# A change to a kernel

A Trainium2 kernel in Tile. Each change is traced through the code before it is run; then its result is given, and at the end why.

## The inputs

From the reference program:

~~~python
D_MODEL = 1024
BATCH = 1
SEQ = 512
DEPTH = 1
CHUNK = 64
N_HEADS = 16
N_KV_HEADS = 4
HEAD_DIM = 64
WINDOW = 128
WINDOW_CHUNKS = WINDOW // CHUNK
N_BUCKETS = 32
MAX_DISTANCE = 128
LRU_WIDTH = D_MODEL
LRU_BLOCKS = 16
LRU_BLOCK = LRU_WIDTH // LRU_BLOCKS
CONV_WIDTH = 4
LRU_C = 8.0
D_FF = 2816
RMS_EPS = 1e-6
Q_W = N_HEADS * HEAD_DIM
KV_W = N_KV_HEADS * HEAD_DIM
IN_W = Q_W + 2 * KV_W + 2 * LRU_WIDTH
N_BRANCHES = 2
NEG_INF = -1e30
kernel_name = "hybrid_rglru_swa_sink_macaron"
_drawn_inputs = setup_inputs
def setup_inputs(seed: int = 0) -> dict:
    key = jax.random.key(seed)
    ks = jax.random.split(key, 32)
    f32 = jnp.float32
    L, D = DEPTH, D_MODEL
    def nrm(k, shape, scale):
        return jax.random.normal(k, shape, f32) * scale
    def gain(k):
        return 1.0 + 0.05 * jax.random.normal(k, (L, D), f32)
    a0 = jax.random.uniform(ks[10], (L, LRU_WIDTH), f32, 0.9, 0.999)
    return {
        "x": jax.random.normal(ks[0], (BATCH, SEQ, D), f32),
        "ffn1_pre_g": gain(ks[1]),
        "ffn1_w1": nrm(ks[2], (L, D, D_FF), D ** -0.5),
        "ffn1_w3": nrm(ks[3], (L, D, D_FF), D ** -0.5),
        "ffn1_w2": nrm(ks[4], (L, D_FF, D), D_FF ** -0.5),
        "ffn1_post_g": gain(ks[5]),
        "mix_pre_g": gain(ks[6]),
        "w_in": nrm(ks[7], (L, D, IN_W), D ** -0.5),
        "conv_w": nrm(ks[8], (L, CONV_WIDTH, LRU_WIDTH), CONV_WIDTH ** -0.5),
        "conv_b": nrm(ks[9], (L, LRU_WIDTH), 0.02),
        "rg_a_w": nrm(ks[11], (L, LRU_BLOCKS, LRU_BLOCK, LRU_BLOCK), LRU_BLOCK ** -0.5),
        "rg_a_b": nrm(ks[12], (L, LRU_WIDTH), 0.1),
        "rg_x_w": nrm(ks[13], (L, LRU_BLOCKS, LRU_BLOCK, LRU_BLOCK), LRU_BLOCK ** -0.5),
        "rg_x_b": nrm(ks[14], (L, LRU_WIDTH), 0.1),
        "lru_lambda": jnp.log(a0) - jnp.log1p(-a0),
        "w_lru_out": nrm(ks[15], (L, LRU_WIDTH, D), LRU_WIDTH ** -0.5),
        "attn_sinks": nrm(ks[16], (L, N_HEADS), 0.5),
        "rel_bias": nrm(ks[17], (N_BUCKETS, N_HEADS), 0.5),
        "w_attn_out": nrm(ks[18], (L, Q_W, D), Q_W ** -0.5),
        "w_gate": nrm(ks[19], (L, D, N_BRANCHES * D), D ** -0.5),
        "b_gate": nrm(ks[20], (L, N_BRANCHES * D), 0.1),
        "w_o": nrm(ks[21], (L, D, D), D ** -0.5),
        "mix_post_g": gain(ks[22]),
        "ffn2_pre_g": gain(ks[23]),
        "ffn2_w1": nrm(ks[24], (L, D, D_FF), D ** -0.5),
        "ffn2_w3": nrm(ks[25], (L, D, D_FF), D ** -0.5),
        "ffn2_w2": nrm(ks[26], (L, D_FF, D), D_FF ** -0.5),
        "ffn2_post_g": gain(ks[27]),
    }
def setup_inputs(seed=0):
    import zlib
    import numpy as np
    out = dict(_drawn_inputs(seed))
    spreads = {}
    factors = {'rg_a_b': 3.773, 'attn_sinks': 8.0, 'ffn2_post_g': 3.935}
    for name, (base, spread) in spreads.items():
        noise = np.random.default_rng([zlib.crc32(name.encode()), seed]).standard_normal(out[name].shape)
        drawn = base * np.exp(spread * noise) if base else spread * noise
        out[name] = __import__('jax').numpy.asarray(drawn.astype(out[name].dtype))
    for name, factor in factors.items():
        out[name] = (out[name] * factor).astype(out[name].dtype)
    return out
~~~

## The kernel

This version passes the check below. Parts that the changes do not touch are left out, as marked.

~~~python
from contextlib import ExitStack
import numpy as np
import concourse.bass as bass
import concourse.tile as tile
from concourse import mybir
from concourse._compat import with_exitstack
from concourse.masks import make_identity
F32 = mybir.dt.float32
F32R = mybir.dt.float32r
AF = mybir.ActivationFunctionType
ALU = mybir.AluOpType
P = 128
SEQ = 512
D = 1024
KT = D // P
D_FF = 2816
FT = D_FF // P
NT = SEQ // P
N_HEADS = 16
N_KV = 4
# ... lines 21 to 40 left out
def hybrid_layer(ctx: ExitStack, tc: tile.TileContext, a: dict, out: bass.AP):
    nc = tc.nc
    act, dve, pool, pe, sp = nc.scalar, nc.vector, nc.gpsimd, nc.tensor, nc.sync
    cp = ctx.enter_context(tc.tile_pool(name="cp", bufs=1))
    sb = ctx.enter_context(tc.tile_pool(name="sb", bufs=NSLOT))
# ... lines 46 to 48 left out
    def slot(shape, dt=F32, name="s"):
        uid[0] += 1
        return sb.tile(shape, dt, tag="slot", name=f"{name}_{uid[0]}")
    def bank(name="ps"):
        uid[0] += 1
        return pp.tile([P, 512], F32, tag="ps", name=f"{name}_{uid[0]}")
    def small(w, name="m", bufs=4):
        uid[0] += 1
        return sm.tile([P, w], F32, tag=f"sm{w}", name=f"{name}_{uid[0]}", bufs={1: 11, 4: 12}.get(w, bufs))
    def f32(ap):
        return ap.bitcast(F32)
    ident = cp.tile([P, P], F32, name="ident")
    vec = cp.tile([P, V_N], F32, name="vec")
    chalf = cp.tile([P, KT], F32, name="chalf")
    cneg = cp.tile([P, KT], F32, name="cneg")
    bhalf = cp.tile([P, 4 * KT + 8], F32, name="bhalf")
    cp.tile([P, 192], F32, name="gap")
    uT = cp.tile([P, 2, KT, SEQ], F32R, name="uT")
    order = []
    def want(name, n):
# ... lines 69 to 74 stand in the diff
        for i in range(n, FT, 2):
# ... lines 76 to 83 stand in the diff
    order += [("xr", i) for i in range(8)]
    order += [("wg", i) for i in range(8)]
    order += [("wk", 0), ("wk", 1), ("wv", 0), ("wv", 1)]
    order += [("wq", 0), ("wq", 1)]
    order += [("xg", i) for i in range(8)]
    att_units = [("lru", 0), ("lru", 1), ("wq", 2), ("wq", 3), ("lru", 2), ("lru", 3), ("wq", 4), ("wq", 5)]
    att_units += [("lru", 4), ("lru", 5), ("lru", 6), ("wq", 6), ("wq", 7), ("lru", 7)]
    att_units += [("wg", i) for i in range(8, 16)]
    order += att_units
    order += [("wao", i) for i in range(8)]
    want("wo", 8)
    want_ffn("w1b", "w3b", NC2)
# ... lines 96 to 102 stand in the diff
            raws[k] = slot([P, D], name=f"raw_{nm}{i}")
            if k in apart:
                n = apart[k]
                src = a[nm][(i - n) * P : (i - n + 2) * P, n * 512 : n * 512 + 512]
                sp.dma_start(out=raws[k].rearrange("p (b c) -> p b c", b=2), in_=src.rearrange("(b p) c -> p b c", p=P))
            else:
                sp.dma_start(out=raws[k], in_=a[nm][i * P : (i + 1) * P, :])
            loaded.add(k)
    def dma_to(n):
        while st["dma"] < min(n, len(order)):
            dma_one(st["dma"])
            st["dma"] += 1
    def split_to(n):
        while st["split"] < min(n, len(order)) and st["split"] not in paired:
            k = st["split"]
            if k in apart:
                st["split"] += 1
                continue
            dma_to(k + 1)
            r = raws.pop(k)
            hi = slot([P, D], F32R, name="whi")
            lo = slot([P, D], F32R, name="wlo")
            act.activation(hi, r, AF.Copy)
            dve.tensor_tensor(out=lo, in0=r, in1=f32(hi), op=ALU.subtract)
            pairs[k] = (hi, lo)
            st["split"] += 1
    def get(nm, i, ahead=2, rawahead=3):
        k = st["get"]
        assert order[k] == (nm, i), (order[k], nm, i)
        dma_to(k + 1 + ahead)
        split_to(k + 1 + ahead)
        dma_to(st["split"] + rawahead)
        st["get"] += 1
        return pairs.pop(k)
    due = []
    now = [0]
    def later(n, fn, rank=1):
        uid[0] += 1
        due.append((now[0] + n, rank, uid[0], fn))
    def point(flush=False):
        now[0] += 1
        while True:
            first = min((d[0] for d in due), default=None)
            if first is None or (first > now[0] and not flush):
                return
            item = min(d for d in due if d[0] == first) if flush else min((d for d in due if d[0] <= now[0]), key=lambda d: d[1:])
            due.remove(item)
            item[3]()
# ... lines 151 to 153 left out
    def mm_feat(ps, w, c0=0, c1=SEQ, xh=None, xl=None):
        wh, wl = w
# ... lines 156 to 169 left out
    def mm_tok(acc, x, t, w, first, last, ns=(0, 1)):
        wh, wl = w
        c = slice(t * P, (t + 1) * P)
        for n in ns:
            s = slice(n * 512, (n + 1) * 512)
            pe.matmul(acc[n], x[:, 0, c], wh[:, s], start=first, stop=False, skip_group_check=True)
            pe.matmul(acc[n], x[:, 0, c], wl[:, s], start=False, stop=False, skip_group_check=True)
            pe.matmul(acc[n], x[:, 1, c], wh[:, s], start=False, stop=last, skip_group_check=True)
    def rstd_of(ssq, scale=1.0, during=lambda: None):
        n = ssq.shape[-1]
        v, s, r, e, r2 = (small(n, x) for x in ("v", "s", "r", "e", "r2"))
# ... lines 181 to 192 left out
    def bcast(name):
        t = slot([P, D], name=f"bc_{name}")
        src = a[name]
        pool.dma_start(out=t, in_=bass.AP(tensor=src.tensor, offset=src.offset, ap=[[0, P], [1, D]]))
        return t
    def post_norm(acc, res, gpost, scale, dst, after=None):
# ... lines 199 to 221 left out
        sp.dma_start(out=keep[t], in_=res)
# ... lines 223 to 237 left out
    def transpose_out(banks, t, xf=None):
        c = slice(t * P, (t + 1) * P)
        for half, ps in enumerate(banks):
            ks = slice(half * 4, half * 4 + 4)
# ... lines 242 to 250 left out
    def tok_gemm(nm, xs, n, R, gpost_name, scale, gpre_name, first, h_src, h_dst, x_to=None, xf=None):
        F = n - R
        acc = {}
# ... lines 254 to 258 left out
        pre = min(2, F)
# ... lines 260 to 279 left out
    def tok_finish(nm, xs, n, F, acc, w, gpost_name, scale, gpre_name, first, h_src, h_dst, x_to, xf):
# ... lines 281 to 298 left out
        for t in range(NT):
# ... lines 300 to 302 left out
            if not gpre_name:
                o = slot([P, D], name="o")
                def store(nn, c, t=t, o=o):
                    sp.dma_start(out=out[t * P : (t + 1) * P, c], in_=o[:, c])
                post_norm(acc[t], res.pop(t), gpost, scale, o, store)
# ... lines 308 to 315 left out
            us[t] = norms(acc[t], t, res.pop(t), gpost, scale, gpre, h_dst)
# ... lines 317 to 325 left out
        for i, key in enumerate(first):
            ws.append(get(*key, ahead=len(first) - 1 - i, rawahead=2))
            bs.append(bank("f"))
            mm_feat(bs[i], ws[i], 0, 256)
            if i == 0:
                tr = transpose_mm(us[t - 1])
                us[t] = norms(acc[t], t, res.pop(t), gpost, scale, gpre, h_dst)
                transpose_out(tr, t - 1, xf)
        transpose_out(transpose_mm(us[t]), t, xf)
        get_ahead()
# ... lines 336 to 398 stand in the diff
                hi, lo, src = pend.pop(0)
                dve.tensor_tensor(out=lo, in0=src, in1=f32(hi), op=ALU.subtract)
        def hi_part(p, src):
# ... lines 402 to 442 stand in the diff
            cur = min(cur, due_ - W2_LEAD) - cost / W2_FILL
            if fn:
                todo.append((cur, due_, fn, k))
        for at_, due_, fn, k in reversed(todo):
# ... lines 447 to 457 stand in the diff
            for t in tt:
                if t not in acc:
# ... lines 460 to 540 stand in the diff
            w[k] = take(k)
            for t in range(NT):
                mm_tok(acc[t], hid[k], t, w[k], False, False)
                if t % 2:
                    point()
        keep_ = keep
        point(True)
        keep_.clear()
        return tok_finish(nm, hid, FT, F, acc, w, gpost_name, scale, gpre_name, first, h_src, h_dst, None, None)
# ... lines 550 to 570 stand in the diff
                    self.f[self.done] = None
                    self.done += 1
                    continue
                hT = slot([P, 2, SEQ], F32R, name="hT")
                split2(hT[:, 0, :], hT[:, 1, :], self.f[self.done])
                self.f[self.done] = None
                self.t[self.done] = hT
# ... lines 578 to 580 left out
    QH = 4 * P
    def mm_s(wa, x, ps, more=False):
        wh, wl = wa
        for k in range(4):
            s = slice(k * P, (k + 1) * P)
            xh, xl = x(0, k), x(1, k)
            first = k == 0 and not more
            pe.matmul(ps, wh[:, s], xh, start=first, stop=False, skip_group_check=True)
            pe.matmul(ps, wl[:, s], xh, start=False, stop=False, skip_group_check=True)
            pe.matmul(ps, wh[:, s], xl, start=False, stop=k == 3, skip_group_check=True)
        point()
    class Pairs:
        def __init__(self, na, nb, f0, X, hid):
            self.jobs = [(nm, f) for f in range(f0, FT, 2) for nm in (na, nb)]
            self.na, self.X, self.hid = na, X, hid
            self.k0 = order.index((na, f0))
            self.w, self.c1 = {}, {}
        def raws(self, m):
            k = self.k0 + 2 * len(self.jobs)
            dma_to(min(self.k0 + 2 * m + 2, k) + max(0, m + 1 - len(self.jobs)))
        def prep(self, m, i):
# ... lines 602 to 609 left out
            W = self.w[m]
            (ra, rb), (s12, s34) = W["r"], W["s"]
            a11, a12, a21, a22 = ra[:, :QH], ra[:, QH:], rb[:, :QH], rb[:, QH:]
            def both(src, w=2 * QH):
                hi = slot([P, w], F32R, name="whi")
                lo = slot([P, w], F32R, name="wlo")
# ... lines 616 to 636 left out
        def run(self, tail, hooks={}):
            X = self.X
            assert st["get"] == st["split"] == self.k0, (st, self.k0)
            st["get"] = st["split"] = self.k0 + 2 * len(self.jobs)
            last = lambda: None
            for n, (nm, f) in enumerate(self.jobs):
                W = self.w.pop(n)
                first = nm == self.na
# ... lines 645 to 690 left out
                def last(W=W, bu=bu, c=c, f=f, first=first):
# ... lines 692 to 710 left out
    def load_w(u, kp):
        nm, i = order[u]
        c = slice(kp * 2 * P, (kp + 1) * 2 * P)
        sp.dma_start(out=raw3[u][:, c], in_=a[nm][i * P : (i + 1) * P, c])
# ... lines 715 to 717 left out
    for _ in range(WARM):
        pe.matmul(psw, warm[:, :P], warm, start=True, stop=True)
    load_x(0, act)
    sp.dma_start(out=vec, in_=a["vec"])
    for kp in range(KT // 2):
# ... lines 723 to 731 left out
        sp.dma_start(out=xs[t], in_=x_t[t])
    hid, X1 = Hidden("w2a"), {}
# ... lines 734 to 746 left out
    def split_first(u, kp):
        c = slice(kp * 2 * P, (kp + 1) * 2 * P)
        hi, lo = pair3[u]
        split2(hi[:, c], lo[:, c], raw3[u][:, c])
    for k in range(KT):
# ... lines 752 to 760 left out
        s_ = slice(k * P, (k + 1) * P)
        for (hi, lo), p_ in zip(pair3, ps):
# ... lines 763 to 783 left out
    p1 = unit("w1a", 2)
# ... lines 785 to 798 left out
    hid.f += [silu_mul(ps[0], ps[1], Rb), silu_mul(ps[2], ps[3], Rb)]
    for i, at_ in ((3, P0A), (4, P0B)):
        later(at_, lambda i=i: pairs_a.prep(0, i))
    def softplus(at0, at1):
        lam = vec[:, V_LAM : V_LAM + KT]
        z = [small(KT, "z", 5) for _ in range(5)]
# ... lines 805 to 807 left out
        steps = []
        def tt(o, x, y):
            steps.append(lambda: dve.tensor_tensor(out=o, in0=x, in1=y, op=ALU.mult))
        def ts(o, x, s1, s2, op0, op1=None):
            kw = {"op1": op1} if op1 else {}
            steps.append(lambda: dve.tensor_scalar(out=o, in0=x, scalar1=s1, scalar2=s2, op0=op0, **kw))
        ts(z[2], z[1], 2.0, None, ALU.add)
        steps.append(lambda: dve.reciprocal(z[2], z[2]))
        tt(z[1], z[1], z[2])
        tt(z[2], z[1], z[1])
        ts(z[3], z[2], 1.0 / 17, 1.0 / 15, ALU.mult, ALU.add)
        for c in (13, 11, 9, 7, 5, 3, 1):
            tt(z[3], z[3], z[2])
            ts(z[3], z[3], 1.0 / c, None, ALU.add)
        tt(z[3], z[3], z[1])
        ts(z[4], lam, -1.0, 0.0, ALU.mult, ALU.max)
        steps.append(lambda: dve.scalar_tensor_tensor(out=z[3], in0=z[3], scalar=2.0, in1=z[4], op0=ALU.mult, op1=ALU.add))
        ts(chalf, z[3], 2.0, None, ALU.mult)
        ts(cneg, z[3], -4.0, None, ALU.mult)
        ts(bhalf, vec[:, V_BA : V_BG + 16], 0.5, None, ALU.mult)
        later(at0, heads)
        for i, step in enumerate(steps):
            later(at1 + i, step, 4)
# ... lines 831 to 837 stand in the diff
    def pair_view(p):
        return lambda e, k: p[e][:, k, :]
    def sums(xf):
        t = [slot([P, 4, 256], name="T") for _ in range(4)]
        dve.tensor_tensor(out=t[0], in0=xf[0, 1], in1=xf[0, 0], op=ALU.subtract)
        dve.tensor_tensor(out=t[2], in0=xf[1, 1], in1=xf[0, 1], op=ALU.subtract)
        dve.tensor_tensor(out=t[1], in0=xf[1, 1], in1=t[0], op=ALU.subtract)
        dve.tensor_tensor(out=t[3], in0=xf[1, 0], in1=t[1], op=ALU.subtract)
        return t
    def to_slots(src):
        p = slot([P, 4, 256], F32R, name="Xh"), slot([P, 4, 256], F32R, name="Xl")
        split2(p[0], p[1], src)
        return pair_view(p)
    def to_uT(src, hh, th):
        v = [uT[:, e, 4 * hh : 4 * hh + 4, th * 256 : th * 256 + 256] for e in range(2)]
        split2(v[0], v[1], src)
        return uview(hh, th)
    xn, tn = {(hh, th): slot([P, 4, 256], name="xn") for hh in range(2) for th in range(2)}, []
    def norm_x(k):
        for th in range(2):
            c = slice(th * 256, th * 256 + 256)
# ... lines 859 to 863 left out
    later(6, lambda: xts.clear())
    later(6, lambda: tn.extend(sums(xn)))
    later(7, lambda: X1.update(b11=to_slots(xn[0, 0])))
    later(9, lambda: X1.update(t1=to_slots(tn[0])))
    later(11, lambda: X1.update(t2=to_slots(tn[1])))
# ... lines 869 to 887 left out
    hid = None
    def rg_load():
# ... lines 890 to 894 left out
        hi = slot([P, KT, P], F32R, name="rghi")
        lo = slot([P, KT, P], F32R, name="rglo")
# ... lines 897 to 901 left out
    def hcol(base, i, r=slice(0, P)):
# ... lines 903 to 908 left out
        for sh in (1, 2, 3):
# ... lines 910 to 912 left out
    def rg_gates(i):
# ... lines 914 to 919 left out
        def products():
            ps = bank("r"), bank("i")
            lo_, hi_ = slice(0, 64), slice(64, P)
            for w_, x_ in ((0, 0), (1, 0), (0, 1)):
                for p_, r in zip(ps, (lo_, hi_)):
                    pe.matmul(p_, rgw[w_][r, i, :], xs[r, x_, :], start=w_ == x_ == 0, stop=x_ == 1)
            def gates():
                for o, p_, src, base in ((lo_, ps[0], lo_, V_BA), (hi_, ps[1], hi_, V_BA), (lo_, ps[0], hi_, V_BX), (hi_, ps[1], lo_, V_BX)):
                    act.activation((t if base == V_BA else ig)[o, :], p_[src, :], AF.Tanh, scale=0.5, bias=hcol(base, i, o))
                dve.scalar_tensor_tensor(out=ig, in0=ig, scalar=1.0, in1=xc, op0=ALU.add, op1=ALU.mult)
            later(1, gates, 2)
        later(RG_LAG, products)
    def rg_decay(i):
# ... lines 933 to 936 left out
        def factors():
            dve.scalar_tensor_tensor(out=ig, in0=e, scalar=1.0, in1=ig, op0=ALU.add, op1=ALU.mult)
            dve.scalar_tensor_tensor(out=e, in0=e, scalar=1.0, in1=t, op0=ALU.add, op1=ALU.mult)
            dve.tensor_scalar(out=e, in0=e, scalar1=-1.0, scalar2=1.0, op0=ALU.mult, op1=ALU.add)
        later(1, factors, 3)
    def rg_scan(i):
        s0, s1 = lru[i]
        t, ig, a_ = s0[:, 1, :], s1[:, 0, :], s1[:, 1, :]
        act.activation(t, t, AF.Sqrt, scale=0.25)
        def scan():
            dve.tensor_tensor(out=ig, in0=t, in1=ig, op=ALU.mult)
            dve.tensor_tensor_scan(t, a_, ig, 0.0, op0=ALU.mult, op1=ALU.add)
# ... lines 949 to 954 stand in the diff
        later(p, lambda i=i: rg_gates(i))
    for i in range(8):
        later(DECAY_AT[i], lambda i=i: rg_decay(i), 3)
        later(SCAN_AT[i], lambda i=i: rg_scan(i), 3)
    xr_ps = dict(enumerate(bs))
    for i in range(4, 8):
        xr_ps[i] = unit("xr", i)
    gz = {}
    def gate_out(i, ps):
        if i % 2 == 0:
            gz[i // 2] = slot([P, 2, SEQ], name="g")
        act.activation(gz[i // 2][:, i % 2, :], ps, AF.Tanh, scale=0.5, bias=hcol(V_BG, i))
    for i in range(8):
        ps = unit("wg", i)
        later(1, lambda i=i, ps=ps: gate_out(i, ps))
    KS = {}
    def k_out(i, ps):
        ks = {r0: slot([P, 2, SEQ], F32R, name="KS") for r0 in (0, 64)}
        for r0, k_ in ks.items():
            act.activation(k_[0:64, 0, :], ps[r0 : r0 + 64, :], AF.Copy)
            act.activation(k_[64:128, 0, :], ps[r0 : r0 + 64, :], AF.Copy)
        for r0, k_ in ks.items():
            dve.tensor_tensor(out=k_[r0 : r0 + 64, 1, :], in0=ps[r0 : r0 + 64, :], in1=f32(k_[r0 : r0 + 64, 0, :]), op=ALU.subtract)
        for r0, k_ in ks.items():
            o0 = 64 - r0
            act.activation(k_[o0 : o0 + 64, 1, :], f32(k_[r0 : r0 + 64, 1, :]), AF.Copy)
            KS[2 * i + r0 // 64] = k_
    for i in range(2):
        ps = unit("wk", i)
        later(1, lambda i=i, ps=ps: k_out(i, ps))
    wv = [get("wv", i) for i in range(2)]
# ... lines 986 to 989 left out
    for t in range(NT):
        ps = bank("v")
        c = slice(t * P, (t + 1) * P)
        o = ps[:, :256]
        for k in range(KT):
            wh, wl = wv[k // 4]
            s = slice((k % 4) * 256, (k % 4 + 1) * 256)
            pe.matmul(o, uT[:, 0, k, c], wh[:, s], start=k == 0, stop=False)
            pe.matmul(o, uT[:, 0, k, c], wl[:, s], start=False, stop=False)
            pe.matmul(o, uT[:, 1, k, c], wh[:, s], start=False, stop=k == KT - 1)
        later(1, lambda t=t, o=o: v_out(t, o))
        point()
    QS = {}
    def q_out(i, ps):
        q_ = slot([P, 2, SEQ], F32R, name="QS")
        sc = HD ** -0.5
        for j, r0 in ((0, 0), (1, 64)):
            act.activation(q_[0:64, j, :], ps[r0 : r0 + 64, :], AF.Copy, scale=sc)
        for j, r0 in ((0, 0), (1, 64)):
            dve.scalar_tensor_tensor(out=q_[64:128, j, :], in0=ps[r0 : r0 + 64, :], scalar=sc, in1=f32(q_[0:64, j, :]), op0=ALU.mult, op1=ALU.subtract)
# ... lines 1010 to 1012 left out
        later(1, lambda i=i, ps=ps: q_out(i, ps))
    ys = []
    def y_out(i, ps):
        t = slot([P, 2, SEQ], name="ge")
        act.activation(t[:, 0, :], ps, AF.Gelu_apprx_tanh)
        dve.tensor_tensor(out=t[:, 1, :], in0=t[:, 0, :], in1=lru.pop(i)[:, 1, :], op=ALU.mult)
# ... lines 1019 to 1024 stand in the diff
    def ya_out(i, ps):
        m = gz[i // 2][:, i % 2, :]
        dve.scalar_tensor_tensor(out=m, in0=m, scalar=1.0, in1=ps, op0=ALU.add, op1=ALU.mult)
    BT, OH, OL, at = {}, {}, {}, {}
    def bias_load(g):
# ... lines 1030 to 1035 left out
    def att_s(g, j):
# ... lines 1037 to 1043 left out
        for hp in range(2):
# ... lines 1045 to 1051 left out
            pss.append(ps)
# ... lines 1053 to 1087 left out
    def att_o(g, j, PH, PL, kts):
# ... lines 1089 to 1098 left out
        def out():
            lo = slot([64, 512], name="ol")
            if j % 2:
                dve.tensor_copy(lo, ps[64:128, :])
            else:
                act.activation(lo, ps[64:128, :], AF.Copy)
            o = slot([P, 2, P], name="o")
            hi_, lo_ = (x.rearrange("p (pr par q) -> p pr par q", pr=2, par=2) for x in (ps[0:64, :], lo))
            for par, r0 in ((0, 0), (1, 64)):
                dve.tensor_tensor(out=o[r0 : r0 + 64, :, :], in0=hi_[:, :, par, :], in1=lo_[:, :, par, :], op=ALU.add)
            later(1, lambda: split(o))
        def split(o):
            act.activation(OH[g][:, :, cq], o, AF.Copy)
            pool.tensor_tensor(out=OL[g][:, :, cq], in0=o, in1=f32(OH[g][:, :, cq]), op=ALU.subtract)
        later(ATT_LAG[5], out)
    steps = [(g, j) for g in range(N_KV) for j in range(4)]
    def emit_step(n):
        g, j = steps[n]
# ... lines 1117 to 1119 left out
    w_lru = get("lru", 0)
    point(True)
    bias_load(0)
    for n in range(len(steps)):
        later(1 + int(n * ATT_STEP) + (n >= 4), lambda n=n: emit_step(n))
    for nm, i in att_units:
        if nm == "lru":
            w = get(nm, i) if i else w_lru
            ps = bank("f")
            mm_feat(ps, w, xh=[y[:, 0, :] for y in ys], xl=[y[:, 1, :] for y in ys])
            later(1, lambda i=i, ps=ps: ya_out(i, ps))
            if i == 7:
                ys.clear()
            continue
        ps = unit(nm, i)
        if nm == "wq":
            later(1, lambda i=i, ps=ps: q_out(i, ps))
        else:
# ... lines 1138 to 1143 stand in the diff
    def mg_out(i, ps):
        t = gz[4 + i // 2][:, i % 2, :]
        dve.scalar_tensor_tensor(out=t, in0=t, scalar=1.0, in1=ps, op0=ALU.add, op1=ALU.mult)
        dve.tensor_tensor(out=t, in0=t, in1=gz[i // 2][:, i % 2, :], op=ALU.add)
        m = slot([P, 2, SEQ], F32R, name="mg")
        act.activation(m[:, 0, :], t, AF.Copy, scale=0.5)
        dve.scalar_tensor_tensor(out=m[:, 1, :], in0=t, scalar=0.5, in1=f32(m[:, 0, :]), op0=ALU.mult, op1=ALU.subtract)
        mg.append(m)
    for i in range(8):
        if i:
            w = get("wao", i)
        ps = bank("f")
        mm_feat(ps, w, xh=xh, xl=xl)
        later(1, lambda i=i, ps=ps: mg_out(i, ps))
    del xh, xl, OH, OL, KS, QS, BT
    xf = {(hh, th): slot([P, 4, 256], name="xf") for hh in range(2) for th in range(2)}
    bs = tok_gemm("wo", mg, KT, RO, "mix_post_g", 1.0, "ffn2_pre_g", [("w1b", 0), ("w3b", 0), ("w1b", 1), ("w3b", 1)], h1, h2, xf=xf)
    hid = Hidden("w2b")
    X2, tn = {"b11": uview(0, 0), "b21": uview(1, 0), "b22": uview(1, 1)}, []
    later(1, lambda: hid.f.append(silu_mul(bs[0], bs[1])))
    later(2, lambda: hid.f.append(silu_mul(bs[2], bs[3])))
    later(1, lambda: tn.extend(sums(xf)))
    later(2, lambda: xf.clear())
    for i in range(3):
        later(2 + i, lambda i=i: X2.update({f"t{i + 1}": to_slots(tn[i])}))
    pairs_b = Pairs("w1b", "w3b", NC2, X2, hid)
    end = 2 * 2 * (NC2 - 2)
    for i, at_ in enumerate((end - 7, end - 4, end - 3, end - 2, end - 1)):
        later(at_, lambda i=i: pairs_b.prep(0, i))
    later(end, lambda: pairs_b.prep(1, 0))
    swiglu_units("w1b", "w3b", 2, NC2, hid)
    point(True)
    X2["t4"] = to_uT(tn[3], 0, 1)
    tn.clear()
    pairs_b.run(w2_ahead)
    X2 = pairs_b = None
    w2_gemm("w2b", hid, "ffn2_post_g", 0.5, None, [], h2, None)
CONV_AT = (0, 1, 2, 4, 5, 6, 8, 10)
RG_AT = (7, 11, 13, 15, 17, 19, 21, 23)
WARM = 9
ATT_STEP = 2.2
ATT_LAG = (1, 1, 4, 1, 3, 1)
RG_LAG = 2
DECAY_AT = (11, 15, 17, 19, 21, 23, 25, 27)
SCAN_AT = (29, 29, 30, 30, 31, 31, 32, 32)
# ... lines 1189 to 1195 stand in the diff
W2_FLUSH = 2.5
NC1 = 6
NC2 = 4
def _cols(w):
    k, f = w.shape
    return np.ascontiguousarray(w.reshape(k // P, P, f // P, P).transpose(2, 1, 0, 3)).reshape(-1, k)
def _chan(v):
    return v.reshape(-1, P).T
def kernel(**inputs):
# ... lines 1205 to 1207 left out
    x = i["x"].reshape(SEQ, D)
    w_in = i["w_in"][0]
    wv = w_in[:, 1280:1536].reshape(2, 4, P, 256).transpose(0, 2, 1, 3).reshape(2 * P, D)
# ... lines 1211 to 1218 left out
    host = {
        "x": x, "xT": x.T, "vec": vec, "onehot": _onehot(), "rel_bias": i["rel_bias"],
        "w1a": _cols(i["ffn1_w1"][0]), "w3a": _cols(i["ffn1_w3"][0]), "w2a": i["ffn1_w2"][0],
        "wq": _cols(w_in[:, :1024]), "wk": _cols(w_in[:, 1024:1280]), "wv": wv,
        "xr": _cols(w_in[:, 1536:2560]), "xg": _cols(w_in[:, 2560:]),
        "rg_a_w": i["rg_a_w"][0], "rg_x_w": i["rg_x_w"][0],
        "lru": _cols(i["w_lru_out"][0]), "wao": _cols(i["w_attn_out"][0]), "wg": _cols(i["w_gate"][0]),
# ... lines 1226 to 1242 left out
~~~

## The check

Each version is built for the chip and then run in the instruction-level simulator with its race detector on. The run must end, and the outputs must be finite and agree with the reference within bounds. A version can fail by a data race, a semaphore race, a deadlock, NaN or inf, wrong values, a read of memory that it has not written, or a refusal by the build. The simulator fills memory that was never written with NaN and refuses most reads of bytes that still belong to an earlier tile. Tile gives a tile its slot at its first write; tiles of one tag take their slots in the order in which the code first writes them, while other ready work may be reordered; a deadlock over slots is found when the kernel is built. The race detector takes semaphore waits and drains, with what follows from them, as order. Queue order serves between TensorE's matmuls and transposes, except in the row-tile case below; on another engine it does not order a compute instruction's write after an earlier compute instruction's read, whatever the distance. It also counts as data races, when nothing orders them, two engines on one PSUM bank and 32-partition quadrant, reads included; two matmuls from different row tiles of one tiling mode into one bank and quadrant; and two Pool instructions in which different Q7 cores both read or both write the same 16 partitions, the cores being counted from each operand's start partition. A wait on an engine's compute instruction covers its earlier compute instructions. Most reads of SBUF or PSUM bytes last written under another tensor's name are refused, padding included.

## Change 1, to the kernel above

~~~diff
--- before.py
+++ after.py
@@ -69,6 +69,7 @@
         order.extend((name, i) for i in range(n))
     paired = set()
     apart = {}
+    loaded = set()
     def want_ffn(na, nb, n):
         for i in range(n):
             order.extend([(na, i), (nb, i)])
@@ -76,8 +77,9 @@
             paired.update(range(len(order), len(order) + 4))
             order.extend([(na, i), (na, i + 1), (nb, i), (nb, i + 1)])
     def want_w2(name):
-        first, n = W2[name][:2]
-        apart.update((len(order) + first + i, i % 2) for i in range(2 * n))
+        first, ns = W2[name][:2]
+        apart.update((len(order) + first + i, i % 2) for i in range(2 * sum(ns)))
+        loaded.update(len(order) + f + 1 for f in PRE.get(name, ()))
         want(name, FT)
     want_ffn("w1a", "w3a", NC1)
     want_w2("w2a")
@@ -96,7 +98,6 @@
     want_w2("w2b")
     st = {"dma": 0, "split": 0, "get": 0}
     raws, pairs = {}, {}
-    loaded = set()
     def dma_one(k):
         if k not in loaded:
             nm, i = order[k]
@@ -336,63 +337,73 @@
         for w_, b in zip(ws, bs):
             mm_feat(b, w_, 256, 512)
         return bs
+    def t12_of(r1, r2):
+        s = slot([P, D], name="T12")
+        dve.tensor_tensor(out=s[:, :QH], in0=r2[:, :QH], in1=r1[:, :QH], op=ALU.subtract)
+        dve.tensor_tensor(out=s[:, QH:], in0=r2[:, QH:], in1=s[:, :QH], op=ALU.subtract)
+        return s
+    def t34_of(r1, r2):
+        dve.tensor_tensor(out=r2[:, :QH], in0=r2[:, QH:], in1=r2[:, :QH], op=ALU.subtract)
+        dve.tensor_tensor(out=r1[:, QH:], in0=r1[:, QH:], in1=r1[:, :QH], op=ALU.subtract)
+        dve.tensor_tensor(out=r1[:, QH:], in0=r1[:, QH:], in1=r2[:, :QH], op=ALU.subtract)
+    PRE_TILES = {}
+    def pre_pair(nm, f, at0, step):
+        made = PRE_TILES.setdefault(nm, {})
+        dram = [tc.dram_tile([P, D], F32, name=f"pre_{nm}{f}_{i}") for i in range(5)]
+        made[f] = [dram[:2], *dram[2:]]
+        r, t = [], {}
+        def load():
+            for n in range(2):
+                r.append(slot([P, D], name="rawp"))
+                src = a[nm][f * P : (f + 2) * P, n * 512 : n * 512 + 512]
+                sp.dma_start(out=r[n].rearrange("p (b c) -> p b c", b=2), in_=src.rearrange("(b p) c -> p b c", p=P))
+        def hi(name, src, w=QH):
+            if w == D:
+                t[name] = slot([P, D], F32R, name="ph"), slot([P, D], F32R, name="pl")
+            else:
+                x = slot([P, 2, QH], F32R, name="pb")
+                t[name] = x[:, 0, :], x[:, 1, :], x
+            t[name] = *t[name], src
+            act.activation(t[name][0], src, AF.Copy)
+        def lo(name):
+            x = t[name]
+            dve.tensor_tensor(out=x[1], in0=x[-1], in1=f32(x[0]), op=ALU.subtract)
+        def store(i, name):
+            x = t.pop(name)
+            if i == 0:
+                for d, y in zip(dram[:2], x):
+                    sp.dma_start(out=d, in_=f32(y))
+            else:
+                sp.dma_start(out=dram[i + 1], in_=f32(x[2].rearrange("p a b -> p (a b)")))
+        def sums34():
+            t34_of(*r)
+            hi("t3", r[1][:, :QH])
+        steps = [
+            (load,),
+            (),
+            (lambda: hi("t12", t12_of(*r), D),),
+            (lambda: lo("t12"), lambda: hi("b22", r[1][:, QH:])),
+            (lambda: store(0, "t12"), lambda: lo("b22")),
+            (sums34, lambda: store(1, "b22")),
+            (lambda: lo("t3"), lambda: hi("t4", r[0][:, QH:])),
+            (lambda: store(2, "t3"), lambda: lo("t4"), lambda: r.clear()),
+            (lambda: store(3, "t4"),),
+        ]
+        for i, fns in enumerate(steps):
+            later(at0 + i * step, lambda fns=fns: [fn() for fn in fns], 4)
+    def pre_at(where):
+        for nm, f, at_, step in PRE_AT.get(where, ()):
+            pre_pair(nm, f, at_, step)
     def w2_gemm(nm, hid, gpost_name, scale, gpre_name, first, h_src, h_dst):
-        W2_A, W2_S, RF, W2_FILL = W2[nm]
+        W2_A, sizes, RF, W2_FILL = W2[nm]
+        n0, F = W2_A + 2 * sum(sizes), FT - RF
         base = order.index((nm, 0))
         acc = {t: [bank("acc"), bank("acc")] for t in range(2)}
         w, H, W = {}, {}, {}
-        pairs_ = list(range(W2_A, W2_A + 2 * W2_S, 2))
-        def regions():
-            for j in range(4):
-                for e in range(2):
-                    yield uT[:, e, 2 * j : 2 * j + 2, :].rearrange("p a b -> p (a b)")
-        free_uT = list(regions())
-        def room(name):
-            return free_uT.pop(0) if free_uT else slot([P, D], F32R, name=name)
-        def h_plain(f):
-            H[f] = {"c": (room("ch"), room("cl"))}
-            return H[f]["c"], hid.c[f].rearrange("p a b -> p (a b)")
-        def h_sums(f):
-            c = hid.c.pop(f)
-            if any(x[0] is H[f]["c"][0] for x in pend):
-                flush()
-            a11, a12, a21, a22 = c[:, 0, :256], c[:, 1, :256], c[:, 0, 256:], c[:, 1, 256:]
-            dve.tensor_tensor(out=a22, in0=a21, in1=a22, op=ALU.add)
-            dve.tensor_tensor(out=a21, in0=a11, in1=a21, op=ALU.subtract)
-            dve.tensor_tensor(out=a11, in0=a22, in1=a11, op=ALU.subtract)
-            dve.tensor_tensor(out=a12, in0=a12, in1=a11, op=ALU.subtract)
-            H[f]["s"] = (room("sh"), room("sl"))
-            return H[f]["s"], c.rearrange("p a b -> p (a b)")
-        def raw(f):
-            if f not in W:
-                k = base + f
-                dma_to(k + 2)
-                W[f] = {"r": (raws.pop(k), raws.pop(k + 1))}
-            return W[f]["r"]
-        def whole(f, a, b, src):
-            hi, lo = slot([P, D], F32R, name="bh"), slot([P, D], F32R, name="bl")
-            W[f][a] = (hi[:, :QH], lo[:, :QH])
-            W[f][b] = (hi[:, QH:], lo[:, QH:])
-            return (hi, lo), src
-        def w_b1(f):
-            return whole(f, "b11", "b21", raw(f)[0])
-        def w_t12(f):
-            r1, r2 = raw(f)
-            s = slot([P, D], name="T12")
-            dve.tensor_tensor(out=s[:, :QH], in0=r2[:, :QH], in1=r1[:, :QH], op=ALU.subtract)
-            dve.tensor_tensor(out=s[:, QH:], in0=r2[:, QH:], in1=s[:, :QH], op=ALU.subtract)
-            return whole(f, "t1", "t2", s)
-        def w_t34(f):
-            r1, r2 = raw(f)
-            dve.tensor_tensor(out=r2[:, :QH], in0=r2[:, QH:], in1=r2[:, :QH], op=ALU.subtract)
-            dve.tensor_tensor(out=r1[:, QH:], in0=r1[:, QH:], in1=r1[:, :QH], op=ALU.subtract)
-            dve.tensor_tensor(out=r1[:, QH:], in0=r1[:, QH:], in1=r2[:, :QH], op=ALU.subtract)
-            return whole(f, "t3", "b22", r2)
-        def w_t4(f):
-            r1 = W[f].pop("r")[0]
-            t = slot([P, 2, QH], F32R, name="t4")
-            W[f]["t4"] = (t[:, 0, :], t[:, 1, :])
-            return W[f]["t4"], r1[:, QH:]
+        groups, f = [], W2_A
+        for n in sizes:
+            groups.append(list(range(f, f + 2 * n, 2)))
+            f += 2 * n
         pend = []
         def flush():
             while pend:
@@ -402,41 +413,119 @@
             act.activation(p[0], src, AF.Copy)
             return (*p, src)
         def task(fn, f):
-            one = fn(f)
-            if one is not None:
-                one = hi_part(*one)
+            new = [hi_part(*x) for x in fn(f)]
             flush()
-            if one is not None:
-                pend.append(one)
+            pend.extend(new)
+        spare = [uT[:, e, 2 * j : 2 * j + 2, :].rearrange("p a (b c) -> p (a b) c", b=2) for j in range(4) for e in range(2)]
+        lent = {}
+        def room(*key):
+            if spare:
+                lent[key] = spare.pop(0)
+                return lent[key]
+            return slot([P, 4, 256], F32R, name=f"h{key[0]}")
+        def quarters(f):
+            return hid.c[f].rearrange("p a (b c) -> p (a b) c", b=2)
+        def h_two(f, kind, i, j):
+            t = room(kind, f, i)
+            H[f, kind, i], H[f, kind, j] = (t[:, 0, :], t[:, 2, :]), (t[:, 1, :], t[:, 3, :])
+            return (t[:, :2, :], t[:, 2:, :]), quarters(f)[:, i : j + 1 : j - i, :]
+        def h_plain(f):
+            t = slot([P, 2, 256], F32R, name="h3")
+            H[f, "c", 3] = t[:, 0, :], t[:, 1, :]
+            return [h_two(f, "c", 0, 2), (H[f, "c", 3], quarters(f)[:, 3, :])]
+        def h_sums(f):
+            c = hid.c[f]
+            if any(x[0] is H[f, "c", 3][0] for x in pend):
+                flush()
+            a11, a12, a21, a22 = c[:, 0, :256], c[:, 1, :256], c[:, 0, 256:], c[:, 1, 256:]
+            dve.tensor_tensor(out=a22, in0=a21, in1=a22, op=ALU.add)
+            dve.tensor_tensor(out=a21, in0=a11, in1=a21, op=ALU.subtract)
+            dve.tensor_tensor(out=a11, in0=a22, in1=a11, op=ALU.subtract)
+            dve.tensor_tensor(out=a12, in0=a12, in1=a11, op=ALU.subtract)
+            return [h_two(f, "s", 0, 3)]
+        def h_rest(f):
+            one = h_two(f, "s", 1, 2)
+            hid.c.pop(f)
+            return [one]
+        def h_done(*keys):
+            for f, kind, j in keys:
+                H.pop((f, kind, j))
+            for k in [k for k in lent if not any((k[1], k[0], j) in H for j in range(4))]:
+                spare.append(lent.pop(k))
+        def raw(f):
+            k = base + f
+            if f not in W:
+                dma_to(k + 2)
+                W[f] = {"r": [raws.pop(k), raws.pop(k + 1, None)]}
+            return W[f]["r"]
+        def whole(f, a, b, src):
+            hi, lo = slot([P, D], F32R, name="bh"), slot([P, D], F32R, name="bl")
+            W[f][a] = (hi[:, :QH], lo[:, :QH])
+            W[f][b] = (hi[:, QH:], lo[:, QH:])
+            return (hi, lo), src
+        def block(f, a, src):
+            t = slot([P, 2, QH], F32R, name=a)
+            W[f][a] = t[:, 0, :], t[:, 1, :]
+            return W[f][a], src
+        def w_b1(f):
+            r = raw(f)[0]
+            if f in pre:
+                del W[f]["r"]
+            return [whole(f, "b11", "b21", r)]
+        def w_t12(f):
+            r1, r2 = raw(f)
+            return [whole(f, "t1", "t2", t12_of(r1, r2))]
+        def w_b22(f):
+            return [block(f, "b22", raw(f)[1][:, QH:])]
+        def w_t3(f):
+            r1, r2 = raw(f)
+            t34_of(r1, r2)
+            return [block(f, "t3", r2[:, :QH])]
+        def w_t4(f):
+            return [block(f, "t4", W[f].pop("r")[0][:, QH:])]
+        def w_load(f, i):
+            src = pre[f][i]
+            if i == 0:
+                (hi, lo), _ = whole(f, "t1", "t2", None)
+                sp.dma_start(out=f32(hi), in_=src[0])
+                sp.dma_start(out=f32(lo), in_=src[1])
+            else:
+                t = slot([P, 2, QH], F32R, name=("b22", "t3", "t4")[i - 1])
+                W[f][("b22", "t3", "t4")[i - 1]] = t[:, 0, :], t[:, 1, :]
+                sp.dma_start(out=f32(t.rearrange("p a b -> p (a b)")), in_=src)
         def tile_(k):
             dma_to(base + k + 1)
             hT = slot([P, 2, SEQ], F32R, name="hT")
-            one = hi_part((hT[:, 0, :], hT[:, 1, :]), hid.f[k])
-            hid.f[k] = None
+            c, hid.f[k] = hid.f[k], None
             hid.t[k] = hT
-            p = slot([P, D], F32R, name="whi"), slot([P, D], F32R, name="wlo")
-            two = hi_part(p, raws.pop(base + k))
-            pairs[base + k] = p
+            p = pairs[base + k] = slot([P, D], F32R, name="whi"), slot([P, D], F32R, name="wlo")
             st["split"] = base + k + 1
-            flush()
-            pend.extend((one, two))
-        n0, F = W2_A + 2 * W2_S, FT - RF
-        PT, PB = 5.44, 1.36 * W2_S
+            return [((hT[:, 0, :], hT[:, 1, :]), c), (p, raws.pop(base + k))]
+        pre = PRE_TILES.get(nm, {})
+        PT = 5.44
         ta = PT * W2_A
-        tb = ta + 7 * PB
-        tf = tb + PT * (F - n0)
         plan = [(PT * k, 1.75, tile_, k) for k in range(2, W2_A)]
-        for i, f in enumerate(pairs_):
-            d = 0.68 * i
-            plan += [(ta + d, 1.14, h_plain, f), (ta + d, 1.14, w_b1, f), (ta + 2 * PB + d, 2.5, h_sums, f), (ta + 2 * PB + d, 2.4, w_t12, f)]
-            plan += [(ta + 4 * PB + d, 3.0, w_t34, f), (ta + 6 * PB + d, 0.6, w_t4, f)]
-        plan += [(tb + PT * (k - n0), 1.75, tile_, k) for k in range(n0, F)]
+        loads = []
+        times = [PT / 2 * i for i in range(1, 2 * W2_A + 1)]
+        for g in groups:
+            PB = 1.36 * len(g)
+            for i, f in enumerate(g):
+                d = 0.68 * i
+                plan += [(ta + d, 1.1, h_plain, f), (ta + d, 1.22, w_b1, f)]
+                plan += [(ta + 2 * PB + d, 2.1, h_sums, f), (ta + 4 * PB + d, 0.7, h_rest, f)]
+                if f in pre:
+                    loads += [(ta + p * PB + d, f, j) for j, p in enumerate((2, 4, 5, 6))]
+                else:
+                    plan += [(ta + 2 * PB + d, 2.6, w_t12, f), (ta + 4 * PB + d, 0.7, w_b22, f)]
+                    plan += [(ta + 5 * PB + d, 2.8, w_t3, f), (ta + 6 * PB + d, 0.7, w_t4, f)]
+            plan += [(ta + PB * (p + 0.5 * i + 0.5) + 1.5, 0.61, None, 0) for p in range(1, 7) for i in range(2)]
+            times += [ta + PB / 2 * i for i in range(1, 15)]
+            ta += 7 * PB
+        tf = ta + PT * (F - n0)
+        plan += [(ta + PT * (k - n0), 1.75, tile_, k) for k in range(n0, F)]
         plan += [(tf + 0.68 * (k - F), 1.75, tile_, k) for k in range(F, FT)]
-        plan += [(ta + PB * (p + 0.5 * i + 0.5) + 1.5, 0.61, None, 0) for p in range(1, 7) for i in range(2)]
         plan.sort(key=lambda x: x[0])
-        times = [PT / 2 * i for i in range(1, 2 * W2_A + 1)]
-        times += [ta + PB / 2 * i for i in range(1, 15)]
-        times += [tb + PT / 2 * i for i in range(1, 2 * (F - n0) + 1)]
+        times += [ta + PT / 2 * i for i in range(1, 2 * (F - n0) + 1)]
         cur = 1e9
         todo = []
         for due_, cost, fn, k in reversed(plan):
@@ -447,11 +536,32 @@
             m = max(1, sum(x <= at_ for x in times))
             later(m, lambda fn=fn, k=k: task(fn, k), 1)
             later(max(m, sum(x <= due_ - W2_FLUSH for x in times)), flush, 3)
+        for due_, f, j in loads:
+            later(max(1, sum(x <= due_ - W2_LOAD for x in times)), lambda f=f, j=j: w_load(f, j), 2)
         def take(k):
             assert st["get"] == base + k and base + k in pairs, (k, st)
             st["get"] += 1
             dma_to(base + k + W2_RAW)
             return pairs.pop(base + k)
+        keep = {}
+        def cp(name, src):
+            if name not in keep:
+                keep[name] = slot([P, 2, 512], name="kp")
+            return keep[name]
+        def out_copy(name, i, src):
+            t = cp(name, src)
+            act.activation(t[:, i, :], src, AF.Copy)
+        def add_in(b, name, i, out=None):
+            dve.tensor_tensor(out=b if out is None else out, in0=b, in1=keep[name][:, i, :], op=ALU.add)
+        def plain(k, t):
+            mm_tok(acc[t], hid[k], t, w[k], k == 0, k == W2_A - 1)
+            if k == W2_A - 1:
+                if t:
+                    out_copy("z" if t < 2 else "y", t % 2, acc[t][1])
+                if t == 1:
+                    out_copy("z", 0, acc[0][1])
+            if t % 2:
+                point()
         for k in range(2):
             w[k] = take(k)
         for tt in ((0, 1), (2, 3)):
@@ -460,81 +570,70 @@
                     acc[t] = [bank("acc"), bank("acc")]
             for k in range(2):
                 for t in tt:
-                    mm_tok(acc[t], hid[k], t, w[k], k == 0, False)
-                    if t % 2:
-                        point()
-        keep = {}
-        def cp(name, src):
-            if name not in keep:
-                keep[name] = slot([P, 2, 512], name="kp")
-            return keep[name]
-        def out_copy(name, i, src):
-            t = cp(name, src)
-            act.activation(t[:, i, :], src, AF.Copy)
-        def add_in(b, name, i):
-            dve.tensor_tensor(out=b, in0=b, in1=keep[name][:, i, :], op=ALU.add)
+                    plain(k, t)
         for k in range(2, W2_A):
             w[k] = take(k)
             for t in range(NT):
-                mm_tok(acc[t], hid[k], t, w[k], False, k == W2_A - 1)
-                if k == W2_A - 1:
-                    if t:
-                        out_copy("z" if t < 2 else "y", t % 2, acc[t][1])
-                    if t == 1:
-                        out_copy("z", 0, acc[0][1])
-                if t % 2:
-                    point()
+                plain(k, t)
         X, Z, Wb, Y = ([acc[i][0] for i in (0, 1)], [acc[i][1] for i in (0, 1)], [acc[i][0] for i in (2, 3)], [acc[i][1] for i in (2, 3)])
         for k in range(W2_A):
             w.pop(k)
-        st["get"] += 2 * W2_S
-        def prod(b, i, ak, bk, start):
-            for n_, f in enumerate(pairs_):
-                wh, wl = W[f][bk]
-                kind, blk = ak
-                h, l = H[f][kind]
-                c = slice(blk * 256 + i * P, blk * 256 + i * P + P)
-                s_ = start and n_ == 0
-                pe.matmul(b, h[:, c], wh, start=s_, stop=False, skip_group_check=True)
-                pe.matmul(b, h[:, c], wl, start=False, stop=False, skip_group_check=True)
-                pe.matmul(b, l[:, c], wh, start=False, stop=n_ == W2_S - 1, skip_group_check=True)
-        def drop(*ks):
-            for f in pairs_:
-                for k_ in ks:
-                    W[f].pop(k_)
+        st["get"] += 2 * sum(sizes)
         def fin(n, fn):
             later(n, fn, 0)
-        for i in range(2):
-            prod(Y[i], i, ("c", 0), "b11", True)
-            out_copy("a", i, Y[i])
-            point()
-        for i in range(2):
-            prod(X[i], i, ("c", 2), "b21", False)
-            fin(1, lambda i=i: add_in(X[i], "a", i))
-            point()
-        for i in range(2):
-            prod(Z[i], i, ("s", 3), "t1", True)
-            dve.tensor_tensor(out=keep["y"][:, i, :], in0=Z[i], in1=keep["y"][:, i, :], op=ALU.add)
-            point()
-        drop("b11", "b21")
-        for i in range(2):
-            prod(Y[i], i, ("s", 0), "t2", False)
-            dve.tensor_tensor(out=keep["z"][:, i, :], in0=Y[i], in1=keep["z"][:, i, :], op=ALU.add)
-            point()
-        for i in range(2):
-            prod(Z[i], i, ("s", 2), "b22", False)
-            fin(1, lambda i=i: add_in(Z[i], "z", i))
-            point()
-        drop("t1", "t2")
-        for i in range(2):
-            prod(Y[i], i, ("s", 1), "t3", False)
-            out_copy("u", i, Y[i])
-            fin(1, lambda i=i: add_in(Y[i], "y", i))
-            point()
-        for i in range(2):
-            prod(Wb[i], i, ("c", 3), "t4", False)
-            fin(1, lambda i=i: add_in(Wb[i], "u", i))
-            point()
+        for g in groups:
+            last = g is groups[-1]
+            def prod(b, i, kind, j, bk, start):
+                for n_, f in enumerate(g):
+                    wh, wl = W[f][bk]
+                    h, l = H[f, kind, j]
+                    c = slice(i * P, i * P + P)
+                    pe.matmul(b, h[:, c], wh, start=start and n_ == 0, stop=False, skip_group_check=True)
+                    pe.matmul(b, h[:, c], wl, start=False, stop=False, skip_group_check=True)
+                    pe.matmul(b, l[:, c], wh, start=False, stop=n_ == len(g) - 1, skip_group_check=True)
+            def drop(hs, *ks):
+                h_done(*((f, *h) for f in g for h in hs))
+                for f in g:
+                    for k_ in ks:
+                        W[f].pop(k_)
+            def into(name, i, b, last=last):
+                add_in(b, name, i, None if last else keep[name][:, i, :])
+            for i in range(2):
+                prod(Y[i], i, "c", 0, "b11", True)
+                out_copy("a", i, Y[i])
+                point()
+            for i in range(2):
+                prod(X[i], i, "c", 2, "b21", False)
+                fin(1, lambda i=i: add_in(X[i], "a", i))
+                point()
+            drop((("c", 0), ("c", 2)), "b11", "b21")
+            for i in range(2):
+                prod(Z[i], i, "s", 3, "t1", True)
+                dve.tensor_tensor(out=keep["y"][:, i, :], in0=Z[i], in1=keep["y"][:, i, :], op=ALU.add)
+                point()
+            for i in range(2):
+                prod(Y[i], i, "s", 0, "t2", False)
+                dve.tensor_tensor(out=keep["z"][:, i, :], in0=Y[i], in1=keep["z"][:, i, :], op=ALU.add)
+                point()
+            drop((("s", 3), ("s", 0)), "t1", "t2")
+            for i in range(2):
+                prod(Z[i], i, "s", 2, "b22", False)
+                fin(1, lambda i=i: into("z", i, Z[i]))
+                point()
+            drop((("s", 2),), "b22")
+            for i in range(2):
+                prod(Y[i], i, "s", 1, "t3", False)
+                out_copy("u", i, Y[i])
+                fin(1, lambda i=i: into("y", i, Y[i]))
+                point()
+            drop((("s", 1),), "t3")
+            for i in range(2):
+                prod(Wb[i], i, "c", 3, "t4", False)
+                fin(1, lambda i=i: add_in(Wb[i], "u", i))
+                point()
+            drop((("c", 3),), "t4")
+            if not last:
+                point()
         H.clear()
         W.clear()
         for k in range(n0, F):
@@ -550,21 +649,28 @@
     def get_ahead():
         split_to(st["get"] + 2)
         dma_to(st["split"] + 3)
-    def silu_mul(ps1, ps3, R=None):
+    def silu_mul(ps1, ps3, R=None, hid=None):
         t = slot([P, 2, SEQ], name="sw")
+        f = len(hid.f) if hid else None
+        if f is not None and f in hid.apart:
+            if f - f % 2 not in hid.c:
+                hid.c[f - f % 2] = slot([P, 2, SEQ], name="cc")
+            o = hid.c[f - f % 2][:, f % 2, :]
+        else:
+            o = t[:, 1, :]
         if R is None:
             act.activation(t[:, 0, :], ps1, AF.Silu)
-            dve.tensor_tensor(out=t[:, 1, :], in0=ps3, in1=t[:, 0, :], op=ALU.mult)
+            dve.tensor_tensor(out=o, in0=ps3, in1=t[:, 0, :], op=ALU.mult)
         else:
             dve.tensor_tensor(out=t[:, 0, :], in0=ps1, in1=R, op=ALU.mult)
             dve.tensor_tensor(out=t[:, 1, :], in0=ps3, in1=R, op=ALU.mult)
             act.activation(t[:, 0, :], t[:, 0, :], AF.Silu)
-            dve.tensor_tensor(out=t[:, 1, :], in0=t[:, 1, :], in1=t[:, 0, :], op=ALU.mult)
-        return t[:, 1, :]
+            dve.tensor_tensor(out=o, in0=t[:, 1, :], in1=t[:, 0, :], op=ALU.mult)
+        return o
     class Hidden:
         def __init__(self, nm):
             self.f, self.t, self.c, self.done = [], {}, {}, 0
-            self.apart = range(W2[nm][0], W2[nm][0] + 2 * W2[nm][1])
+            self.apart = range(W2[nm][0], W2[nm][0] + 2 * sum(W2[nm][1]))
         def to(self, n):
             while self.done < min(n, len(self.f)):
                 if self.done in self.apart:
@@ -831,7 +937,7 @@
     def swiglu_units(na, nb, f0, f1, hid, R=None, p1=None):
         for f in range(f0, f1):
             p1, p3 = p1 or unit(na, f), unit(nb, f)
-            later(1, lambda p1=p1, p3=p3: hid.f.append(silu_mul(p1, p3, R)))
+            later(1, lambda p1=p1, p3=p3: hid.f.append(silu_mul(p1, p3, R, hid)))
             p1 = None
     def uview(hh, th):
         return lambda e, k: uT[:, e, 4 * hh + k, th * 256 : th * 256 + 256]
@@ -949,6 +1055,7 @@
             lru[i] = s0
         later(SCAN_LAG[i], scan, 3)
     lru = {}
+    pre_at("xr")
     for i, p in enumerate(CONV_AT):
         later(p, lambda i=i: conv(xr_ps[i], i))
     for i, p in enumerate(RG_AT):
@@ -1019,6 +1126,7 @@
         y = slot([P, 2, SEQ], F32R, name="y")
         split2(y[:, 0, :], y[:, 1, :], t[:, 1, :])
         ys.append(y)
+    pre_at("xg")
     for i in range(8):
         ps = unit("xg", i)
         later(1, lambda i=i, ps=ps: y_out(i, ps))
@@ -1138,6 +1246,7 @@
             later(1, lambda i=i, ps=ps: gate_out(i, ps))
     w = get("wao", 0)
     point(True)
+    pre_at("wao")
     xh = [OH[k // 2][:, k % 2, :] for k in range(KT)]
     xl = [OL[k // 2][:, k % 2, :] for k in range(KT)]
     mg = []
@@ -1189,7 +1298,10 @@
 SCAN_LAG = (1, 2, 2, 3, 3, 4, 4, 5)
 NSLOT = 43
 RO = 6
-W2 = {"w2a": (6, 4, 6, 0.95), "w2b": (10, 4, 4, 0.95)}
+W2 = {"w2a": (6, (4,), 6, 0.95), "w2b": (2, (4, 4), 4, 0.95)}
+PRE = {"w2b": (2, 4, 6, 8)}
+PRE_AT = {"xr": [("w2b", 2, 2, 2)], "xg": [("w2b", 4, 1, 2)], "wao": [("w2b", 6, 1, 1), ("w2b", 8, 8, 1)]}
+W2_LOAD = 14
 P0A, P0B = 6, 8
 W2_LEAD = 2.5
 W2_RAW = 4
~~~

### Trace

**1. Hunks in order.**
- `loaded` moves above `want_w2`; its old definition goes.
- `want_w2`: `apart` spans `2 * sum(ns)`; the second unit of each `PRE` pair is marked loaded.
- New `t12_of`, `t34_of`, `pre_pair`: w2b sums are split early into F32R slots and stored to five F32 DRAM tiles per pair.
- `w2_gemm`: groups of pairs; `uT` regions are lent and returned; `w_load` DMAs the DRAM tiles into F32R slots; the plan is rebuilt; `plain` is new; the seven products run per group.
- `silu_mul` may write into `hid.c`; `swiglu_units` passes `hid`; `Hidden.apart` uses `sum`.
- `pre_at` at "xr", "xg", "wao"; constants.

**2. Indices.** w2b: `W2_A`=2, groups [2,4,6,8] and [10,12,14,16], n0=18, F=18. So `range(n0, F)` is empty and 18..21 form the tail. w2a: one group [6,8,10,12], n0=14, F=16. `loaded` holds base+3, 5, 7, 9, so `dma_one` skips them, and `raws.pop(k + 1, None)` tolerates the gap. Pre pairs use only r1 in `w_b1`. `split_to` steps over `apart` indices without touching `raws`. The indices agree.

**3. Sums.** r1 = [b11|b21], r2 = [b12|b22], where columns 0:512 and 512:1024 of w2 give r1 and r2. T12 = [b12−b11 | b22−t1]. `t34_of` leaves b22−b12 in `r2[:, :QH]` and t4 in `r1[:, QH:]`, as the old `w_t34` did. It reads b22 without writing it, so the separate `b22` split is safe. It overwrites b21: `w_t3` is due at ta+5PB, after `w_b1`. In `pre_pair`, `w_b1` uses a fresh load instead.

**4. `pre_pair` steps.** `t[name] = *t[name], src` gives (hi, lo, src) for t12 and (hi, lo, x, src) for blocks. `x[-1]` is src and `x[2]` the whole tile. `zip(dram[:2], x)` stores hi and lo. Stores 1..3 go to `dram[2..4]`, which match `pre[f][1..3]` as b22, t3, t4. `lo("b22")` is traced one step before `sums34`, and `lo("t3")` and `lo("t4")` read sources that nothing rewrites. Pair 8 ends at offset 16 after "wao"; it is traced before any `w_load`. Store and load touch the same DRAM tile, which Tile tracks as a write followed by a read.

**5. Are the hidden pairs for f=2,3 in `hid.c`?** `swiglu_units("w1b","w3b",2,4,hid)` calls `silu_mul` with `len(hid.f)`=2, then 3. Entries 0 and 1 are due at 1 and 2, and two `unit` calls precede the scheduling, so they are appended first. f=2 creates `hid.c[2]` and f=3 fills its second half. Pairs 4 and up come from `last` in `Pairs.run`, whose lines are left out. For w2a, f<6 lies outside `apart`, so the output stays in `t`.

**6. Quarters.** `quarters` gives 0=a11, 1=a21, 2=a12, 3=a22. `h_plain` splits (0,2) by slice `0:3:2` and 3 alone. `h_sums` splits (0,3) by `0:4:3` and `h_rest` splits (1,2). hi goes to `t[:, :2]` and lo to `t[:, 2:]`, so H[i]=(t0,t2) and H[j]=(t1,t3), which is consistent. Can `h_sums` overwrite `c` while a lo is pending? Both `h_plain` items enter `pend` together, and the identity test on `H[f,"c",3][0]` flushes them first.

**7. Timing in w2b, group 0.** ta=10.88, PB=5.44, `times` step 2.72. Working backwards with `W2_FILL` 0.95, group 0 and group 1 preparation pulls many tasks to m=1. In sorted order, `h_plain(2..8)` are due 10.88 to 12.92. They must be traced before the first `prod`, which follows 4 points (`t % 2` over two tt and two k). Each has at_ ≤ due−2.5−cost, below 9.3, so m ≤ 3, and the flush comes at ≤ 3. Loads: t12 is due 21.76, minus 14 gives 7.76, point 2; it is used after point 8. b22 goes at point 6, t3 at 8, t4 at 10, each before its use at 12, 14, 16. `w_load` indexes `W[f]`, which `raw` creates. `w_b1(8)` is due 12.92 and its load comes at 23.8−14=9.8, point 3. `w_b1(8)` has at_ ≤ 9.1, point ≤ 3, and rank 1 before rank 2. The key exists.

**8. `plain` with `W2_A`=2.** For tt=(0,1), k=1: t=1 copies `acc[1][1]` and `acc[0][1]` into z. For tt=(2,3) the copies go to y. Every bank is started at k=0, so X and Wb have their bits set.

**9. Two groups.** Group 0 starts Y with P1 and adds it into X through `a`. Z starts with the t1 product and adds into y. Y then accumulates t2 and adds into z. With `last` false, `into` writes the sums to `keep` rather than the banks. X and Wb stay in PSUM, written by VectorE in fp32; the PSUM page of the Trainium skill states that such writes leave the written-bits unchanged, so later matmuls add. Group 1 restarts Y and Z. Are the deferred reads traced before the restarts? `into("y",1)` is due one point later and runs within the Wb loop. `add_in(Wb[1],"u",1)` is scheduled before the point of its own trip, so it also runs in time. `last=last` binds per group, and the lambda's `into` runs before redefinition. The algebra per group equals the old one, and the totals add.

**10. Lent `uT`.** Eight regions go to c(2..8) and s03(2..8). `h_done` returns a region once no `(f, kind, j)` remains in `H`. A key ("c",f,0) returns after c0 and c2 are dropped only if ("c",3) is also gone; it is not, so the return waits until t4. A key ("s",f,0) returns once all s of that f are gone. If `h_rest(f)` were not yet traced at the drop of s3 and s0, the s03 region is dead anyway. Is a region returned while freshly filled? `H` is set in the same call as `lent`, so no. Reuse writes follow traced reads of `uT`, which Tile orders. In w2a the later `transpose_out` writes to `uT` come after all products.

**11. Operand legality.** `w_load` writes `f32(hi)`, an F32 view, from F32 DRAM, so source and destination dtypes match. The DMA page of the Trainium skill says a float32r destination always casts and needs GpSimd; the bitcast avoids that on SP. The tile is then fed to an F32R matmul, though its writer was a plain DMA. Whether the build requires a rounding producer, the Trainium skill does not say. The bytes are those of already rounded values. `tc.dram_tile` is not used elsewhere in the printed code, so its presence cannot be confirmed from that.

**12. Slots.** `NSLOT` stays 43. `pre_pair` holds about five slots at once, during the LRU, xg and wao phases, whose live counts depend on lines left out. In w2b at the start: up to 14 cc tiles plus plain hidden tiles, 8 b1 slots, 8 t12 slots, 4 h3, raws and 2 keeps. That is near 43, and `dma_to` prefetch adds more. A slot wait on SP can block later loads. Tasks are traced ahead of their consumers, and raws and cc tiles free as the splits finish. No definite cycle can be formed from the printed lines.

**13. Weighing.** No certain fault appears in indices, algebra, PSUM flags or trace order. Two risks remain: slot pressure at 43, which would show as a deadlock at build, and the DMA-written F32R operand, which would show as a refusal. The riskiest new access is `sp.dma_start(out=f32(hi), in_=src[0])`. The matching-dtype bitcast and the earlier traced `store` close it as far as the code shows. The forecast is a pass, with moderate confidence.

Verdict before the run: it passes the check (chance of passing: 52 in 100).

### Result

The version deadlocked.

~~~text
DeadlockException: Deadlock detected!
Tile bh_2267_10702 (needed by I-10704, InstActivation from kernel.py::413) is waiting for a slot of tag 'slot' of pool 'sb' (bufs=43); all of that tag's slots are held by bh_2245_10628, bh_2251_10640, bh_2258_10669, bl_2246_10629, bl_2252_10641, bl_2259_10670, cc_1894_8932, cc_1926_9178, cc_1958_9424, cc_1990_9670, cc_2022_9916, cc_2053_10160, h3_2202_10419, h3_2205_10427, h3_2208_10436, h3_2212_10447, h3_2237_10598, h3_2247_10631, h3_2254_10660, h3_2263_10693, hc_2238_10599, hc_2248_10632, hc_2255_10661, hc_2264_10694, hs_2231_10559, hs_2232_10561, hs_2233_10564, hs_2234_10580, kp_2216_10482, [cut]
If the tiles on a line above must be live at the same time, raise bufs= for their tag or give some of them another tag.
  line 1350, in kernel: with tile.TileContext(nc) as tc:
~~~

## Trying a fix

`bh_2267`, the high half of `w_b1(16)` in the second group of w2b, finds all 43 slots held. The backward pass, with `W2_FILL` 0.95, puts `h_plain` and `w_b1` of pairs 10 to 16 at points 7 to 10, yet their products start after point 19. By point 10 they ask for 16 split slots and 8 raws beside the first group's tiles. By count the cut list ends in three `kp`, eight raws and four `t3`. The first group's `t4` loads, mostly at point 11, and its "u" copy come behind `bh_2267`, so its `h3` tiles cannot go. Planning `groups` in one backward pass set this off. One repair is to hold later groups back until the first releases; delaying their tasks does so without more slots.

~~~diff
--- before.py
+++ after.py
@@ -534,4 +534,6 @@
                 todo.append((cur, due_, fn, k))
         for at_, due_, fn, k in reversed(todo):
+            if any(k in g for g in groups[1:]):
+                at_ = due_ - W2_LEAD
             m = max(1, sum(x <= at_ for x in times))
             later(m, lambda fn=fn, k=k: task(fn, k), 1)
~~~

Pairs 10 to 16 now start at point 17, after the first group's `t3` and `hs` go, so `c` uses returned `uT` regions. About 38 slots are live there and about 40 at point 21 with the second `T12` splits. Every split and flush still precedes its product: points 17, 21, 25, 27 and 29 against 19, 23, 27, 29 and 31. Left-out lines and the untested DRAM tiles feeding F32R matmuls remain the main risks. Chance of passing: 71 in 100.

The patched version passed the check.

The pass confirms that starting pairs 10 to 16 within `W2_LEAD` of their due time ends the slot deadlock with `NSLOT` still 43, and that the DRAM tiles feeding F32R matmuls are accepted; the patched version was not run on a chip. The slot totals stay hand counts. The patch cures the fault for the check. It gives up the second group's `W2_FILL` pacing and much of its overlap with the first group's products.

## Why change 1 failed

The rule comes from the message's advice and the allocation order: tiles of one tag that must be live together have to fit its `bufs`, and a tile first written later in the code cannot overtake one that waits. What protected these lines before was that `w2_gemm` prepared only one set of four pairs, so no second set of split tiles could queue ahead of the `t4` tiles that end the first.

On a chip. The build stops while the instructions are being ordered, so no program exists and nothing reaches a chip.

The trace in hindsight. Step 12 named the risk and left it open: "That is near 43" and "No definite cycle can be formed from the printed lines." It counted only the start of w2b, with "4 h3", and did not count the point where group 1's tiles join group 0's. Step 7 saw that the backward pass pulls preparation early, but group 1's first task lands at point 7, not at m=1, and that overlap was not followed up.

Step 10 saw that "c" regions return only at t4 but did not follow through: with `spare` empty, `h_rest` and group 1's `h_plain` take whole slots. Step 12's 14 `cc` tiles is too many: a `cc` tile holds two hidden units, so the eight pairs of the two groups make eight, and pairs 18 and 20 could likely add two in lines left out.

Step 9 also misplaced `into("y", 1)`: `fin(1, ...)` precedes the `point()` of its own trip, so it runs there and not in the Wb loop, which is harmless. Step 11's doubts about the DMA-written F32R operand and `tc.dram_tile` did not come true, since the patched version keeps both and passes. Step 13 kept slot pressure as a risk but forecast a pass, which was wrong.

To carry over. When a change adds a second group whose preparation is scheduled ahead into a shared tag of fixed `bufs`, count the live tiles where the groups overlap. Include small tiles that take a full slot and fallbacks taken when a borrowed region list is empty. A full tag is not a fault by itself: check that enough held tiles can go without needing a tile that is first written behind the one that waits.
